# A change to a kernel

A Trainium2 kernel in raw Bass. Each change is traced through the code before it is run; then its result is given, and at the end why.

## The inputs

From the reference program:

~~~python
D_MODEL = 1024
BATCH = 1
SEQ = 256
DEPTH = 2
D_FF = 2816
NORM_EPS = 1e-6
N_BRANCH = 4
GDN_HEADS = 4
GDN_DK = 64
GDN_DV = 64
GDN_CONV = 4
GDN_CHUNK = 64
S5_GROUPS = 16
S5_GROUP_WIDTH = 16
S5_STATE = 64
S5_WIDTH = S5_GROUPS * S5_GROUP_WIDTH
LRU_WIDTH = 256
LRU_BLOCKS = 4
LRU_BLOCK_WIDTH = LRU_WIDTH // LRU_BLOCKS
LRU_CONV = 4
LRU_C = 8.0
RET_HEADS = 4
RET_DK = 64
RET_DV = 64
RET_CHUNK = 128
ROPE_BASE = 10000.0
BRANCH_WIDTH = 256
IN_SPLITS = (
    GDN_HEADS * (2 * GDN_DK + GDN_DV),
    GDN_HEADS * GDN_DV,
    GDN_HEADS,
    GDN_HEADS,
    S5_WIDTH,
    LRU_WIDTH,
    LRU_WIDTH,
    RET_HEADS * RET_DK,
    RET_HEADS * RET_DK,
    RET_HEADS * RET_DV,
    RET_HEADS * RET_DV,
    N_BRANCH * D_MODEL,
)
N_IN = sum(IN_SPLITS)
kernel_name = "hybrid_gdn_s5_rglru_retnet_macaron"
F32 = jnp.float32
~~~

The reference program's inputs, by name, type and shape:

~~~text
x: float32 [1, 256, 1024]
positions: int32 [1, 256]
ffn1_norm: float32 [2, 1024]
ffn1_w_gate: float32 [2, 1024, 2816]
ffn1_w_up: float32 [2, 1024, 2816]
ffn1_w_down: float32 [2, 2816, 1024]
mix_norm: float32 [2, 1024]
w_in: float32 [2, 1024, 6920]
gdn_conv_w: float32 [2, 4, 768]
gdn_a_log: float32 [2, 4]
gdn_dt_bias: float32 [2, 4]
gdn_norm_w: float32 [2, 64]
s5_lambda_re: float32 [2, 16, 64]
s5_lambda_im: float32 [2, 16, 64]
s5_b_re: float32 [2, 16, 64, 16]
s5_b_im: float32 [2, 16, 64, 16]
s5_c_re: float32 [2, 16, 16, 64]
s5_c_im: float32 [2, 16, 16, 64]
s5_d: float32 [2, 16, 16]
s5_log_dt: float32 [2, 16]
s5_w_glu: float32 [2, 256, 256]
s5_b_glu: float32 [2, 256]
lru_conv_w: float32 [2, 4, 256]
lru_conv_b: float32 [2, 256]
lru_w_a: float32 [2, 4, 64, 64]
lru_b_a: float32 [2, 256]
lru_w_i: float32 [2, 4, 64, 64]
lru_b_i: float32 [2, 256]
lru_lambda: float32 [2, 256]
ret_norm_w: float32 [2, 256]
w_branch: float32 [2, 4, 256, 1024]
w_out: float32 [2, 1024, 1024]
ffn2_norm: float32 [2, 1024]
ffn2_w_gate: float32 [2, 1024, 2816]
ffn2_w_up: float32 [2, 1024, 2816]
ffn2_w_down: float32 [2, 2816, 1024]
final_norm: float32 [1024]
~~~

## The kernel

This version passes the check below. Parts that the changes do not touch are left out, as marked.

~~~python
import math
import numpy as np
import concourse.bass as bass
from concourse import mybir
from contextlib import ExitStack
F32 = mybir.dt.float32
F32R = mybir.dt.float32r
ALU = mybir.AluOpType
ACT = mybir.ActivationFunctionType
P = 128
SEQ, DM, DFF, DEPTH = 256, 1024, 2816, 2
KD = DM // P
MF = DFF // P
# ... lines 14 to 16 left out
NST = 8
# ... lines 18 to 21 left out
LEVELS = 6
# ... lines 23 to 40 left out
_at = 0
for _name, _n in [("ident", 128), ("one", 1), ("freq", 1), ("fnorm", 8), ("bo", 128), ("incl", 128),
                  ("lev", 128 * LEVELS), ("perm", 128), ("rmask", 4 * 256)]:
    CCOLS[_name] = (_at, _at + _n)
# ... lines 45 to 50 stand in the diff
def _pieces():
    out = []
    def pair(name):
        out.extend([(f"{name}.0", 8, None), (f"{name}.1", 8, name)])
    def first_two(a, b):
        out.extend((f"{name}.{o}", 8, name if o else None) for o in range(2) for name in (a, b))
    def ffn(f):
        first_two(f"gu{f}_0", f"gu{f}_1")
        for m in range(2, MF):
            pair(f"gu{f}_{m}")
        for j in range(4):
            for o in range(2):
                for n, (a, b) in enumerate(DOWN_K):
                    if j == 3:
                        unit = f"dn{f}_3{'ab'[o]}" if n == 2 else None
                    else:
                        unit = f"dn{f}_{j}" if (o, n) == (1, 2) else None
                    out.append((f"dn{f}_{j}.{3 * o + n}", b - a, unit))
# ... lines 69 to 93 left out
for _name, _n, _ in STREAM:
    PIECE_AT[_name] = _at
    _at += P * P * _n
BY_POOL = [i for i, (_n, _, _) in enumerate(PIECES)
# ... lines 98 to 104 stand in the diff
SIDE = ([("lr", "act"), ("li", "act"), ("l2q", "act"), ("l2k", "act"), ("rowt", "act"), ("eb", "act"),
         ("ktr", "dve"), ("vtr", "dve")]
        + [(n, "dve") for n in ("gb0", "gb1", "kk0", "bb0", "kk1", "bb1", "pq0", "pq1", "qk0", "qk1")]
        + [u for lv in range(LEVELS) for u in
# ... lines 109 to 118 left out
    layer = 0
class Units:
# ... lines 121 to 126 left out
    def bank(self, name):
        return self.banks[self.at(name) % len(self.banks)]
    def ready(self, name):
        return self.at(name) + 1
    def up_to(self, i):
        return sum(1 for _, _, engine in self.order[:i + 1] if engine == self.order[i][2])
    def previous(self, name):
        i = self.at(name) - len(self.banks)
# ... lines 135 to 141 stand in the diff
        base = -(-nc.sbuf_base // 32) * 32
        ctx.enter_context(nc.sbuf_tensor("slab", [P, SLAB + 8], F32))
        place = {"": 0}
        def sb(name, cols, dt=F32, over=None, skip=0):
            if over is None:
# ... lines 147 to 152 left out
        def two(name, n=2, t=SEQ, dt=F32, over=None, skip=0):
            return sb(name, n * t, dt, over, skip)[:].rearrange("p (k t) -> p k t", k=n)
# ... lines 155 to 160 left out
        xh = two("xh", KD, dt=F32R)
        wide = sb("wide", 32 * SEQ)[:].rearrange("p (k t) -> p k t", k=32)
        hh = two("hh", MF, dt=F32R, over="wide")
# ... lines 164 to 167 left out
        qkvp = two("qkvp", 6, SEQ + 3)
        qkv = two("qkv", 6)
        zz, su, ly = two("zz"), two("su"), two("ly")
        lxp = two("lxp", 2, SEQ + 3)
        ret = two("ret", 8)
        rq, rk, rg, rv = (ret[:, 2 * i:2 * i + 2, :] for i in range(4))
        flat8 = two("flat8", 8)
        brh = sb("brh", 8 * SEQ, F32R, over="flat8")[:].rearrange("p (n k t) -> p n k t", n=NB, k=2)
        sb("before_xl", 32)
        xl = two("xl", KD, dt=F32R)
# ... lines 178 to 181 left out
        dec, attn, low, mt = (mats(i) for i in (0, 1, 2, 5))
# ... lines 183 to 185 left out
        lowc = dec
# ... lines 187 to 193 left out
        tmpA, tmpB, tmpC, tmpD, tmpE, tmpF = (two("tmp" + c) for c in "ABCDEF")
        brl = [two("brl0", dt=F32R, over="qkv"), two("brl1", dt=F32R, over="qkv", skip=2 * SEQ),
               two("brl2", dt=F32R, over="egb"), two("brl3", dt=F32R, over="qkv", skip=4 * SEQ)]
        small = sb("small", 176)
        invb = two("invb", 1)[:, 0, :]
        mgh, mgl = (two(f"mg{part}", KD, dt=F32R, over="big", skip=8 * SEQ * i) for i, part in ((1, "h"), (2, "l")))
# ... lines 200 to 205 stand in the diff
        scm = big[:, 16 * SEQ:16 * SEQ + 4 * 384].rearrange("p (h c) -> p h c", h=4)
        psum = [ctx.enter_context(nc.psum_tensor(f"bank{i}", [P, 512], F32)) for i in range(8)]
        main = Units(MAIN, psum[0:3])
# ... lines 209 to 215 stand in the diff
            "raw0", "raw1", "raw2", "high", "low_dve", "low_pool", "part", "main", "main_dve", "main_act", "side", "side_dve", "side_act", *PER_LAYER)}
        per_layer = {}
        def S(name):
            if name in once:
                return once[name]
            if (Now.layer, name) not in per_layer:
                per_layer[Now.layer, name] = nc.alloc_semaphore(f"{name}_{Now.layer}")
            return per_layer[Now.layer, name]
        def since(name, n):
            return once[name], Now.layer * PER_LAYER[name] + n
        def par_(name, a=0, b=None):
            lo, hi = PCOLS[name]
            return par[:, lo + a:(lo + b if b is not None else hi)]
# ... lines 229 to 235 left out
        def halves(ap, n=2):
            return ap.rearrange("p (k t) -> p k t", k=n)
        def over(ap, n):
            return ap.unsqueeze(1).to_broadcast([P, n, ap.shape[-1]])
        ident, bo = cst_("ident"), cst_("bo")
# ... lines 241 to 247 left out
        rms_col, inv_rms = small[:, 172:174], small[:, 174:176]
# ... lines 249 to 268 left out
        def piece_at(name):
            return Now.layer * NP + PIECE_INDEX[name]
# ... lines 271 to 279 left out
        def merged(m):
            return side.banks[2][:, (m % 2) * SEQ:(m % 2 + 1) * SEQ]
        def r32(ap):
            return ap.bitcast(F32)
        highs, lows = [0], [0]
        def sync_first(sp):
            sp.dma_start(cst[:, 0:EARLY], consts[:, 0:EARLY]).then_inc(once["small_loads"], 16)
            sp.dma_start(slot(raw, 0), weight_piece(0)).then_inc(once["raw0"], 16)
            sp.dma_start(par[:, 0:NORMS], layer_params(0)[:, 0:NORMS]).then_inc(S("norms"), 16)
            sp.dma_start(slot(raw, 1), weight_piece(1)).then_inc(once["raw1"], 16)
            sp.dma_start(x[:, 0:4, :], x_in[:, 0:4, :]).then_inc(once["x_load"], 16)
            sp.dma_start(x[:, 4:8, :], x_in[:, 4:8, :]).then_inc(once["x_load2"], 16)
            sp.dma_start(slot(raw, 2), weight_piece(2)).then_inc(once["raw2"], 16)
            sp.dma_start(ropec.bitcast(mybir.dt.int32), positions).then_inc(once["position_load"], 16)
# ... lines 294 to 299 left out
        def sync_layer(sp):
            for i in range(max(Now.layer * NP, RAW_SLOTS), (Now.layer + 1) * NP):
                sp.wait_ge(*low_ready(i - RAW_SLOTS))
                sp.dma_start(slot(raw, i), weight_piece(i)).then_inc(once[f"raw{i % RAW_SLOTS}"], 16)
                if i == 10:
                    sp.dma_start(par[:, NORMS:], layer_params(0)[:, NORMS:]).then_inc(S("par"), 16)
                if i == 16:
# ... lines 307 to 313 stand in the diff
        def tensor_layer(pe):
            mm = nc.tensor.matmul
            def piece(name):
                i = piece_at(name)
# ... lines 318 to 323 left out
            def main_bank(name):
                if main.previous(name):
                    who, taken = main.previous(name)
                    pe.wait_ge(once[f"main_{who}"], taken)
                return main.bank(name)
# ... lines 329 to 333 left out
            def keep_busy(n, bank=4):
                for _ in range(n):
                    mm(psum[bank][:, 0:P], ident, ident, start=True, stop=True)
            def sum_of_first(which):
                pe.wait_ge(S("sq_added"), which + 1)
                for j in range(2):
                    mm(sum_banks[j][:, 0:1], squared[:, 0, j * P:(j + 1) * P], one_col, start=True, stop=False)
            def sum_of_last(which):
                keep_busy(4)
                pe.wait_ge(*since("squares", 5 * which + 5))
# ... lines 344 to 354 stand in the diff
                else:
                    ps = (main_bank(unit) if o == 0 else main.bank(unit))[:, o * SEQ:(o + 1) * SEQ]
# ... lines 357 to 362 stand in the diff
                    if k in at:
                        at[k]()
                    last = product(ps, (wh[:, k, :], wl[:, k, :]), (high[:, k, :], low[:, k, :]), k == 0, k == KD - 1)
                last.then_inc(S("main" if PIECES[PIECE_INDEX[f"{unit}.{o}"]][2] else "part"), 1)
            def pair(unit):
                half(unit, 0)
                half(unit, 1)
            def column_sums():
                pe.wait_ge(once["squares_added"], 2)
                for j in range(2):
                    for k in range(2):
                        last = mm(sum_banks[j][:, 0:1], squared[:, k, j * P:(j + 1) * P], one_col, start=(k == 0), stop=(k == 1))
                last.then_inc(once["sums_in"], 1)
            def late_sums(which):
                sum_of_first(which)
                pe.wait_ge(*since("squares", 5 * which + 5))
                for j in range(2):
# ... lines 380 to 398 stand in the diff
                for k in range(KD):
                    if k in early:
                        early[k]()
                    pe.wait_ge(*arrived(k))
                    for u, ps, (wh, wl) in zip(units, banks, tiles):
                        last = product(ps[:, 0:SEQ], (wh[:, k, :], wl[:, k, :]), (high[:, k, :], low[:, k, :]), k == 0, k == KD - 1)
                        if k == KD - 1:
                            last.then_inc(S("main" if PIECES[PIECE_INDEX[f"{u}.0"]][2] else "part"), 1)
                for u, at in zip(units, (mid, late)):
                    if len(UNIT_PIECES[u]) > 1:
# ... lines 409 to 415 stand in the diff
                    def sums_of_last_layer():
                        Now.layer -= 1
                        late_sums(2)
                        Now.layer += 1
                    first_two(units, scaled, 0, early={6: sums_of_last_layer}, mid={2: lambda: late_inverse(1)})
                else:
                    first_two(units, scaled, 0, late={1: column_sums})
                    late_inverse(1)
                for m in range(2, MF):
                    pair(f"gu{f}_{m}")
                for j in range(4):
                    unit = f"dn{f}_{j}"
                    for o in range(2):
                        if j == 3:
                            ps = main_bank(f"{unit}{'ab'[o]}")[:, 0:SEQ]
                        else:
                            ps = (main_bank(unit) if o == 0 else main.bank(unit))[:, o * SEQ:(o + 1) * SEQ]
                        for n, (k0, k1) in enumerate(DOWN_K):
                            if (j, o, n) == (3, 1, 2) and which_after is not None:
                                sum_of_first(which_after)
                            name = f"{unit}.{3 * o + n}"
                            wh, wl = piece(name)
                            for m in range(k0, k1):
                                if j == 0 and o == 0:
                                    pe.wait_ge(*since("hidden", MF * (f - 1) + m + 1))
                                last = product(ps, (wh[:, m - k0, :], wl[:, m - k0, :]), (hh[:, m, :], hl[:, m, :]),
                                               m == 0, m == MF - 1)
                            last.then_inc(S("main" if PIECES[PIECE_INDEX[name]][2] else "part"), 1)
                if which_after is not None:
                    sum_of_last(which_after)
# ... lines 446 to 457 stand in the diff
            pe.wait_ge(S("lru_conv"), 1)
            xc = tmpA
            for unit, wname in (("lr", "wa"), ("li", "wi")):
                ps = side_bank(unit)
# ... lines 462 to 478 left out
            ps, tiles = main_bank("rv"), [piece("rv.0"), piece("rv.1")]
# ... lines 480 to 528 left out
            def s5_in(s):
# ... lines 530 to 532 left out
                mm(ps[:, SEQ:512], par_("sbi", c, c + P)[r], su[r, s // 4, :], start=True, stop=True).then_inc(S("side"), 1)
# ... lines 534 to 704 left out
        def scalar_layer(act):
            A = nc.scalar.activation
            chain = [0]
            def link(ins):
                chain[0] += 1
                ins.then_inc(S("act"), 1)
                act.wait_ge(S("act"), chain[0])
            split = highs
            def split_to(n):
                for i in range(split[0], min(n, DEPTH * NP)):
                    act.wait_ge(once[f"raw{i % RAW_SLOTS}"], 16 * (i // RAW_SLOTS + 1))
                    if i >= SLOTS:
                        act.wait_ge(*piece_used(i - SLOTS))
                    A(slot(whi, i), slot(raw, i), ACT.Copy).then_inc(once["high"], 1)
                split[0] = max(split[0], n)
            def ahead(unit):
                split_to(last_piece(unit) + 3)
            def squares(which):
                name = ("dn1_", "wo", "dn2_")[which]
                for unit, tiles in ((f"{name}0", slice(0, 2)), (f"{name}1", slice(2, 4)), (f"{name}2", slice(4, 6)),
                                    (f"{name}3a", slice(6, 7)), (f"{name}3b", slice(7, 8))):
                    if tiles.start == 6:
                        split_to(last_piece(f"{name}3") + (4 if name == "wo" else 2))
                    else:
                        split_to(last_piece(unit.rstrip("b")) + (4 if tiles.start == 7 else 5))
# ... lines 730 to 756 stand in the diff
            def high_merged():
                for k in range(KD):
                    split_to(last_piece(f"mg{k}") + 5)
                    act.wait_ge(*since("summed", k + 1))
                    A(mgh[:, k, :], merged(k), ACT.Copy).then_inc(S("sum_high"), 1)
            def stack_masks():
# ... lines 763 to 766 left out
                A(chunk_ident[0:64], ident[0:64, 0:64], ACT.Copy).then_inc(once["masks"], 1)
                A(chunk_ident[64:P], ident[64:P, 64:P], ACT.Copy).then_inc(once["masks"], 1)
            def rms(which):
                act.wait_ge(*since("sums", which + 1))
# ... lines 771 to 778 stand in the diff
                A(hh[:, m, :], tmpC[:, m % 2, :], ACT.Copy).then_inc(S("hh"), 1)
            def silus(f, ms):
                for m in ms:
                    ahead(f"gu{f}_{m}")
                    act.wait_ge(*since("gated", MF * (f - 1) + m + 1))
                    A(tmpB[:, m % 2, :], tmpB[:, m % 2, :], ACT.Silu).then_inc(S(f"silu{f}"), 1)
                    if m:
                        high_hidden(f, m - 1)
                if m == MF - 1:
                    high_hidden(f, m)
            if not Now.layer:
# ... lines 790 to 798 stand in the diff
                split_to(4)
                act.wait_ge(once["pre_pool"], 1)
                A(scratch, eps_col, ACT.Sqrt)
                split_to(5)
# ... lines 803 to 813 left out
            A(ly_, lq, ACT.Exp, scale=-1.0).then_inc(S("pexp"), 1)
# ... lines 815 to 823 left out
            A(sinE, turns_b, ACT.Sin, scale=SIN_SCALE).then_inc(S("tables"), 1)
            split_to(piece_at("dn1_0.4") + 1)
            act.wait_ge(S("tables"), 1)
            A(turns_b, turns_b, ACT.Abs).then_inc(S("tables"), 1)
            split_to(piece_at("dn1_0.5") + 1)
            act.wait_ge(S("tables"), 2)
            A(cosE, turns_b, ACT.Sin, scale=-SIN_SCALE, bias=quarter_col).then_inc(S("tables"), 1)
# ... lines 831 to 842 stand in the diff
            split_to(piece_at("qkv2.0") + 1)
# ... lines 844 to 857 stand in the diff
            A(tmpF[:, 0, :], tmpC[:, 0, :], ACT.Exp)
            for n in range(NCH):
                c = slice(64 * n, 64 * n + 64)
                last = A(tmpF[:, 1, c], tmpC[:, 0, c], ACT.Exp, scale=-1.0, bias=tmpC[:, 0, 64 * n + 63:64 * n + 64])
            last.then_inc(S("egc"), 1)
            def copied(unit, dst):
                ahead(unit)
                act.wait_ge(S("main"), main.ready(unit))
                A(dst, halves(main.bank(unit)[:]), ACT.Identity).then_inc(S("main_act"), 1)
            first_taps(2)
            copied("lx", lxp[:, :, 3:])
            act.wait_ge(S("main_act"), main.taken("lx"))
# ... lines 870 to 876 left out
            A(qkvp[:, :, 3:], qkv, ACT.Tanh, scale=0.5).then_inc(S("conv_t"), 1)
            copied("z", zz)
            act.wait_ge(S("main_act"), main.taken("z"))
            A(tmpE, zz, ACT.Tanh, scale=0.5).then_inc(S("zt"), 1)
            act.wait_ge(S("silu_q"), 1)
            A(mx_sq[:, 0:2, :], qkv[:, 0:2, :], ACT.Square, scale=0.5).then_inc(S("qk_sq"), 1)
            A(mx_sq[:, 2:4, :], qkv[:, 2:4, :], ACT.Square, scale=0.5).then_inc(S("qk_sq"), 1)
            ahead("rq")
            for unit, dst, hb in (("lr", tmpB, hba), ("li", tmpD, hbi)):
                act.wait_ge(S("side"), side.ready(unit))
                A(dst[:, 0, :], side.bank(unit)[:, 0:SEQ], ACT.Tanh, scale=0.5, bias=hb[:, 0:1])
                A(dst[:, 1, :], side.bank(unit)[:, SEQ:512], ACT.Tanh, scale=0.5, bias=hb[:, 1:2]).then_inc(S("side_act"), 1)
            act.wait_ge(S("log_a"), 1)
            A(tmpF, tmpC, ACT.Exp, scale=2.0)
            A(tmpE, tmpC, ACT.Tanh, scale=-1.0).then_inc(S("lru_t"), 1)
# ... lines 892 to 896 left out
            for unit, dst in (("l2q", mx_sq[:, 0:2, :]), ("l2k", mx_sq[:, 2:4, :])):
                act.wait_ge(S("side"), side.ready(unit))
                A(dst, halves(side.bank(unit)[:]), ACT.Sqrt, scale=float(DH), bias=eps_col).then_inc(S("side_act"), 1)
            act.wait_ge(S("lru_q"), 1)
            A(tmpE, tmpE, ACT.Sqrt, scale=0.25).then_inc(S("lru_m"), 1)
# ... lines 902 to 904 left out
            A(tmpD, tmpD, ACT.Tanh, scale=GELU_C).then_inc(S("gelu_t"), 1)
            act.wait_ge(S("side"), side.ready("rowt"))
            A(rowT, halves(side.bank("rowt")[:, 0:SEQ]), ACT.Identity).then_inc(S("side_act"), 1)
            copied("rv", rv)
            def gate(i):
                ahead(f"g{i}")
                act.wait_ge(S("main"), main.ready(f"g{i}"))
                if i == 11:
                    act.wait_ge(*since("s5x", 8))
                if i == 15:
                    act.wait_ge(S("branch2"), 1)
                A(gates[:, 2 * i:2 * i + 2, :], halves(main.bank(f"g{i}")[:]), ACT.Tanh, scale=0.5).then_inc(S("main_act"), 1)
            ahead("g0")
            act.wait_ge(S("side"), side.ready("eb"))
            A(egb, halves(side.bank("eb")[:]), ACT.Exp).then_inc(S("side_act"), 1)
# ... lines 920 to 929 left out
            for lv in range(LEVELS):
                for hp in range(2):
                    act.wait_ge(S("side"), side.ready(f"t{hp}_{lv}"))
                    A(flat(mt if lv else mx)[:, hp, :], side.bank(f"t{hp}_{lv}")[:, 0:256], ACT.Identity).then_inc(S("side_act"), 1)
# ... lines 934 to 937 left out
            A(tmpE, tmpE, ACT.Tanh, scale=GELU_C).then_inc(S("s5gt"), 1)
            act.wait_ge(S("side"), side.ready("u"))
            A(uu, halves(side.bank("u")[:]), ACT.Identity).then_inc(S("side_act"), 1)
            for n in range(2):
                act.wait_ge(S("side"), side.ready(f"w{n}"))
                A(of_chunk(wT, n), of_chunk_bank(f"w{n}"), ACT.Identity).then_inc(S("side_act"), 1)
            gate(11)
            def inter(n):
                act.wait_ge(S("side"), side.ready(f"oi{n}"))
                A(go[:, :, 64 * n:64 * n + 64], halves(side.bank(f"oi{n}")[:, 0:P]), ACT.Identity).then_inc(S("side_act"), 1)
# ... lines 948 to 950 left out
            A(tmpA, rg, ACT.Tanh, scale=0.5).then_inc(S("rgt"), 1)
            inter(2)
            act.wait_ge(S("side"), side.ready("ro"))
            A(tmpB, halves(side.bank("ro")[:]), ACT.Identity).then_inc(S("side_act"), 1)
# ... lines 955 to 957 left out
            act.wait_ge(S("side"), side.ready("glu"))
            A(tmpF[:, 0, :], side.bank("glu")[:, 0:SEQ], ACT.Tanh, scale=0.25, bias=hbg[:, 0:1])
            A(tmpF[:, 1, :], side.bank("glu")[:, SEQ:512], ACT.Tanh, scale=0.25, bias=hbg[:, 1:2]).then_inc(S("side_act"), 1)
            act.wait_ge(S("side_dve"), side.taken("rm"))
            A(tmpC, tmpB, ACT.Square).then_inc(S("ro_sq"), 1)
            act.wait_ge(S("side_dve"), side.taken("oa1"))
            A(tmpD, go, ACT.Square).then_inc(S("go_sq"), 1)
            act.wait_ge(S("side"), side.ready("gs"))
            A(tmpD, halves(side.bank("gs")[:]), ACT.Sqrt, bias=eps_col).then_inc(S("side_act"), 1)
            act.wait_ge(S("side"), side.ready("rv2"))
            A(tmpC, halves(side.bank("rv2")[:]), ACT.Sqrt, bias=eps_col).then_inc(S("side_act"), 1)
# ... lines 969 to 972 left out
            gate(14)
            gate(15)
            high_merged()
# ... lines 976 to 982 stand in the diff
            rms(2)
        def pool_layer(pool):
            tt = nc.gpsimd.tensor_tensor
            def low_parts(names):
                for i in [Now.layer * NP + i for i in BY_POOL if PIECES[i][0].split(".")[0] in names]:
                    pool.wait_ge(once["high"], i + 1)
# ... lines 989 to 995 stand in the diff
                tt(brl[n], src, r32(brh[:, n]), ALU.subtract).then_inc(S(f"branch{n}"), 1)
            def level_blocks(lv):
                for hp in range(2):
# ... lines 999 to 1002 left out
                    else:
                        pool.wait_ge(S("side"), side.ready(f"t{hp}_{lv - 1}"))
                    tt(lowc[:, hp].rearrange("p t j c -> p (t j) c"), low[:, hp].rearrange("p t j c -> p (t j) c"),
                       over(lev[:, lv, 0:64], 4), ALU.mult).then_inc(S("lowc"), 1)
            def s5_back(s):
                ss, xs = (tmpC, tmpD)[s % 2], (tmpE, tmpF)[s % 2]
                pool.wait_ge(*since("s5s", s + 1))
                if s >= 1:
                    pool.wait_ge(*since("s5x", s))
                if s >= 2:
                    pool.wait_ge(*since("s5y", s - 1))
                tt(xs, ss, over(cosE[:, s, :], 2), ALU.mult)
                tt(s5n, ss, over(sinE[:, s, :], 2), ALU.mult).then_inc(S("pool"), 1)
                pool.wait_ge(*since("pool", s + 1))
                tt(xs[:, 0, :], xs[:, 0, :], s5n[:, 1, :], ALU.subtract)
                tt(xs[:, 1, :], xs[:, 1, :], s5n[:, 0, :], ALU.add).then_inc(S("s5x"), 1)
            def add_squares(which):
                for k in range(1, KD - 1):
                    pool.wait_ge(*since("squares", which * 5 + (k // 2 + 1 if k < 6 else 4)))
                    tt(squared[:, 0, :], squared[:, 0, :], squared[:, k, :], ALU.add).then_inc(S("sq_step" if k < KD - 2 else "sq_added"), 1)
                    if k < KD - 2:
                        pool.wait_ge(S("sq_step"), which * (KD - 3) + k)
# ... lines 1025 to 1034 left out
            for hp in range(2):
                pool.wait_ge(*since("lowc", hp + 1))
                tt(my[:, hp].rearrange("p t j c -> p (t j) c"), over(chunk_ident, 4), lowc[:, hp].rearrange("p t j c -> p (t j) c"),
                   ALU.subtract).then_inc(S("y_first"), 1)
            for lv in range(LEVELS):
                if lv + 1 < LEVELS:
                    level_blocks(lv + 1)
                if lv + 2 == LEVELS:
                    pool.wait_ge(*since("lowc", 2 * LEVELS))
# ... lines 1044 to 1055 left out
        def vector_layer(dve):
            V = nc.vector
            chain = [0]
            def link(ins):
                chain[0] += 1
                ins.then_inc(S("dve"), 1)
                dve.wait_ge(S("dve"), chain[0])
            split = lows
            def split_to(n):
                for i in [i for i in range(split[0], min(n, DEPTH * NP)) if i % NP in BY_DVE]:
                    dve.wait_ge(once["high"], i + 1)
                    V.tensor_tensor(slot(wlo, i), slot(raw, i), r32(slot(whi, i)), ALU.subtract).then_inc(S("low_dve"), 1)
                split[0] = max(split[0], n)
# ... lines 1069 to 1090 stand in the diff
            def low_hidden(f, m):
                dve.wait_ge(*since("hh", MF * (f - 1) + m + 1))
                V.tensor_tensor(hl[:, m, :], tmpC[:, m % 2, :], r32(hh[:, m, :]), ALU.subtract).then_inc(S("hidden"), 1)
            def hidden(f, m):
                dve.wait_ge(S(f"silu{f}"), m + 1)
                if m >= 2:
                    dve.wait_ge(*since("hidden", MF * (f - 1) + m - 1))
                V.tensor_tensor(tmpC[:, m % 2, :], tmpB[:, m % 2, :], main.bank(f"gu{f}_{m}")[:, SEQ:512], ALU.mult).then_inc(S("main_dve"), 1)
            def up(f, ms):
# ... lines 1100 to 1106 stand in the diff
                        hidden(f, m - 1)
                    if m >= 2:
                        low_hidden(f, m - 2)
                if m == MF - 1:
                    hidden(f, m)
                    low_hidden(f, m - 1)
                    low_hidden(f, m)
            def down(name, scale, low=None, between=None):
                for j in range(4):
                    if j < 3:
                        split_to(last_piece(f"{name}{j}") + 4)
                    else:
                        split_to(last_piece(f"{name}3") + (3 if name == "wo" else 1))
                    for unit, tiles in ((f"{name}{j}", slice(2 * j, 2 * j + 2)),) if j < 3 else ((f"{name}3a", slice(6, 7)), (f"{name}3b", slice(7, 8))):
                        if tiles.start == 7:
                            split_to(last_piece(f"{name}3") + 4)
                        n = tiles.stop - tiles.start
                        dve.wait_ge(S("main"), main.ready(unit))
                        ps = halves(main.bank(unit)[:, 0:n * SEQ], n)
                        if name == "wo":
                            V.scalar_tensor_tensor(x[:, tiles, :], ps, scale, x[:, tiles, :], ALU.mult, ALU.add).then_inc(S("main_dve"), 1)
                        else:
                            link(V.scalar_tensor_tensor(ps, ps, scale, over(invb, n), ALU.mult, ALU.mult))
                            V.tensor_tensor(x[:, tiles, :], x[:, tiles, :], ps, ALU.add).then_inc(S("main_dve"), 1)
                        if j < 3:
                            split_to(last_piece(unit) + 5)
                        elif tiles.start == 6:
                            split_to(last_piece(f"{name}3") + (4 if name == "wo" else 2))
                        if low:
                            low(range(tiles.start, tiles.stop))
                    if between and j == 1:
                        between()
            def rope_turns():
# ... lines 1140 to 1151 left out
            if not Now.layer:
# ... lines 1153 to 1161 left out
                V.reciprocal(inv_rms, rms_col).then_inc(once["inv_in"], 1)
# ... lines 1163 to 1172 left out
                link(V.tensor_scalar(sm["n1"], sm["th"], 1.0 / TWO_PI, quarter, ALU.mult, ALU.add))
                link(V.tensor_scalar(sm["n1"], sm["n1"], ROUND, -ROUND, ALU.add, ALU.add))
                link(V.scalar_tensor_tensor(r, sm["n1"], -PI_C[0], sm["th"], ALU.mult, ALU.add))
                link(V.scalar_tensor_tensor(r, sm["n1"], -PI_C[1], r, ALU.mult, ALU.add))
                link(V.scalar_tensor_tensor(r, sm["n1"], -PI_C[2], r, ALU.mult, ALU.add))
# ... lines 1178 to 1265 left out
            link(V.scalar_tensor_tensor(ci, ci, -1.0, c2, ALU.mult, ALU.subtract))
            turn_tables(0)
            turn_tables(1)
            for m in range(13, MF):
# ... lines 1270 to 1280 stand in the diff
            for n in range(NCH):
                c = slice(64 * n, 64 * n + 64)
                last = V.tensor_tensor_scan(tmpC[:, 0, c], cst_("one").to_broadcast([P, 64]), tmpC[:, 1, c], 0.0, ALU.mult, ALU.add)
            last.then_inc(S("gc"), 1)
            split_to(piece_at("lx.0"))
# ... lines 1286 to 1321 left out
            V.scalar_tensor_tensor(qkv, qkvp[:, :, 3:], 1.0, qkv, ALU.add, ALU.mult).then_inc(S("silu_q"), 1)
# ... lines 1323 to 1334 left out
            dve.wait_ge(S("main_act"), main.taken("ly"))
# ... lines 1336 to 1351 left out
            V.scalar_tensor_tensor(qkv[:, 2:4, :], qkv[:, 2:4, :], 0.5, mx_sq[:, 2:4, :], ALU.mult, ALU.mult).then_inc(S("k_normed"), 1)
            dve.wait_ge(S("k_normed"), 1)
            split_to(piece_at("g1.0") + 1)
            dve.wait_ge(S("side"), side.ready("ktr"))
# ... lines 1356 to 1413 left out
                V.tensor_tensor_scan(ss[:, 0, :], mag, tmpA[:, 0, :], 0.0, ALU.mult, ALU.add).then_inc(S("s5s"), 1)
# ... lines 1415 to 1524 left out
            def gated(m):
# ... lines 1526 to 1531 left out
                V.tensor_tensor(merged(m), a[:, 0, :], b[:, 1, :], ALU.add).then_inc(S("summed"), 1)
            def low_merged(m):
                dve.wait_ge(*since("sum_high", m + 1))
                V.tensor_tensor(mgl[:, m, :], merged(m), r32(mgh[:, m, :]), ALU.subtract).then_inc(S("merged"), 1)
# ... lines 1536 to 1542 left out
                    V.scalar_tensor_tensor(t, gbr[:, 2 * ab:2 * ab + 2, m, :], 1.0, halves(main.bank(unit)[:]), ALU.add, ALU.mult).then_inc(S("main_dve"), 1)
# ... lines 1544 to 1603 left out
def _weight_pieces(a, l):
    def tiles(w):
# ... lines 1606 to 1608 left out
    def pair(name, w):
        for o in range(w.shape[1]):
            out[f"{name}.{o}"] = w[:, o]
# ... lines 1612 to 1622 left out
    ba = np.zeros((DM, P), np.float32)
# ... lines 1624 to 1626 left out
    pair("ba", tiles(ba))
    for i in range(3):
        pair(f"qkv{i}", tiles(col["qkv"][:, 256 * i:256 * i + 256]))
# ... lines 1630 to 1644 left out
    this, after = _weight_pieces(a, l), _weight_pieces(a, (l + 1) % DEPTH)
# ... lines 1646 to 1740 left out
~~~

## The check

Each version is built for the chip and then run in the instruction-level simulator with its race detector on. The run must end, and the outputs must be finite and agree with the reference within bounds. A version can fail by a data race, a semaphore race, a deadlock, NaN or inf, wrong values, a read of memory that it has not written, or a refusal by the build. The simulator fills memory that was never written with NaN and refuses most reads of bytes that still belong to an earlier tile.

## Change 1, to the kernel above

~~~diff
--- before.py
+++ after.py
@@ -45,6 +45,7 @@
     _at += _n
 NCST = _at
 EARLY = CCOLS["bo"][0]
+LATE_PROJ = ["ba", "qkv0", "qkv1"]
 PROJ = ["ba", "qkv0", "qkv1", "qkv2", "lx", "ly", "su", "z", "rq", "rk", "rg", "rv"]
 SLAB = 53152
 DOWN_K = [(0, 8), (8, 15), (15, 22)]
@@ -98,7 +99,7 @@
            if _n.startswith("mg") or _n in [f"g{_k}.1" for _k in range(11, 16)] + ["wo0.0", "wo1.0"]]
 BY_DVE = [i for i in range(len(PIECES)) if i not in BY_POOL]
 MAIN = ([(f"gu1_{m}", "dve") for m in range(MF)] + [(f"dn1_{j}", "dve") for j in ("0", "1", "2", "3a", "3b")]
-        + [("invm", "dve")] + [(n, "act") for n in PROJ] + [(f"g{i}", "act") for i in range(16)]
+        + [(n, "dve" if n in LATE_PROJ else "act") for n in PROJ] + [(f"g{i}", "act") for i in range(16)]
         + [(f"mg{m}{ab}", "dve") for m in range(KD) for ab in "ab"] + [(f"wo{i}", "dve") for i in ("0", "1", "2", "3a", "3b")]
         + [(f"gu2_{m}", "dve") for m in range(MF)] + [(f"dn2_{j}", "dve") for j in ("0", "1", "2", "3a", "3b")])
 LEVEL_UNITS = [()] + [("xy",)] * (LEVELS - 2) + [("ty",)]
@@ -135,7 +136,7 @@
         return (self.order[i][2], self.up_to(i)) if i >= 0 else None
     def taken(self, name):
         return self.up_to(self.at(name))
-PER_LAYER = {"xf": KD - 1, "xh": 3 * KD, "scaled": 2 * KD, "gated": 2 * MF, "inverse": 2, "inv_copied": 2, "hh": 2 * MF, "hidden": 2 * MF, "squares": 15, "sums": 3, "rms": 3, "inv_rms": 3, "normed_dve": KD // 2, "normed_pool": KD // 2, "lowc": 2 * LEVELS, "sum_high": KD, "summed": KD, "merged": KD, "s5s": NST, "s5x": NST, "s5y": NST, "pool": NST}
+PER_LAYER = {"xf": KD, "xh": 4 * KD, "scaled": 3 * KD, "gated": 2 * MF, "inverse": 3, "inv_copied": 3, "hh": 2 * MF, "hidden": 2 * MF, "squares": 15, "sums": 3, "rms": 3, "inv_rms": 3, "normed_dve": KD // 2, "normed_pool": KD // 2, "lowc": 2 * LEVELS, "sum_high": KD, "summed": KD, "merged": KD, "s5s": NST, "s5x": NST, "s5y": NST, "pool": NST}
 def trunk(nc, weights, params, consts, positions, x_in, y_out):
     ctx = ExitStack()
     with ctx:
@@ -200,6 +201,7 @@
         ropec, ropes = two("ropec", 1)[:, 0, :], two("ropes", 1)[:, 0, :]
         mx_sq = big[:, 32 * P:40 * P].rearrange("p (k t) -> p k t", k=4)
         turns_a, turns_b = flat8, ret
+        xrh, xrl = two("xrh", KD, dt=F32R, over="ret"), two("xrl", KD, dt=F32R, over="qkv")
         squared = flat8
         s5n = lxp[:, :, 3:]
         go = ly
@@ -209,7 +211,7 @@
         side = Units(SIDE, psum[3:7])
         ybank = psum[7]
         sum_banks = psum[6:8]
-        inv_bank = psum[5]
+        inv_bank, norm_bank = psum[5], psum[4]
         once = {n: nc.alloc_semaphore(n) for n in (
             "small_loads", "masks", "position_load", "x_load", "x_load2", "tables_load", "pre_dve", "remainders",
             "squares_in", "squares_added", "sums_in", "rms_in", "inv_in", "pre_act", "pre_pool", "fin_dve", "fin_pe", "stored",
@@ -307,7 +309,7 @@
                     sp.dma_start(cst[:, EARLY:], consts[:, EARLY:]).then_inc(once["tables_load"], 16)
                 if Now.layer + 1 < DEPTH and i == piece_at("dn2_0.0"):
                     sp.wait_ge(*since("hh", MF + MF // 2))
-                    sp.wait_ge(*since("scaled", 2 * KD))
+                    sp.wait_ge(*since("scaled", 3 * KD))
                     Now.layer += 1
                     sp.dma_start(par[:], layer_params(Now.layer)).then_inc(S("par"), 16)
                     Now.layer -= 1
@@ -344,11 +346,6 @@
                 for j in range(2):
                     last = mm(sum_banks[j][:, 0:1], squared[:, KD - 1, j * P:(j + 1) * P], one_col, start=False, stop=True)
                 last.then_inc(S("sums"), 1)
-            def inverse_norms(norm):
-                ps = main_bank(f"inv{norm}")
-                for j in range(2):
-                    last = mm(ps[:, j * P:(j + 1) * P], inv_rms[:, j:j + 1].to_broadcast([P, P]), ident, start=True, stop=True)
-                last.then_inc(S("main"), 1)
             def half(unit, o, at={}):
                 if f"{unit}{'ab'[o]}" in main.names:
                     ps = main_bank(f"{unit}{'ab'[o]}")[:, 0:SEQ]
@@ -357,6 +354,8 @@
                 wh, wl = piece(f"{unit}.{o}")
                 if unit.startswith("wo"):
                     high, low = mgh, mgl
+                elif unit in LATE_PROJ:
+                    high, low = xrh, xrl
                 else:
                     high, low = xh, xl
                 for k in range(KD):
@@ -380,19 +379,23 @@
                     last = mm(sum_banks[j][:, 0:1], squared[:, KD - 1, j * P:(j + 1) * P], one_col, start=False, stop=True)
                 last.then_inc(S("sums"), 1)
             def late_inverse(f):
-                if f == 2:
+                if f == "m":
+                    pe.wait_ge(*since("inv_rms", 1))
+                elif f == 2:
                     pe.wait_ge(*since("inv_rms", 2))
                 elif Now.layer:
                     pe.wait_ge(*since("inv_rms", 0))
                 else:
                     pe.wait_ge(once["inv_in"], 1)
                 for j in range(2):
+                    if f == "m":
+                        mm(norm_bank[:, j * P:(j + 1) * P], inv_rms[:, j:j + 1].to_broadcast([P, P]), ident, start=True, stop=True)
                     last = mm(inv_bank[:, j * P:(j + 1) * P], inv_rms[:, j:j + 1].to_broadcast([P, P]), ident, start=True, stop=True)
                 last.then_inc(once["inverse"], 1)
             def norm_tile(k):
                 return since("normed_pool" if k % 2 else "normed_dve", k // 2 + 1)
             def first_two(units, arrived, wait, bank=4, early={}, mid={}, late={}):
-                high, low = (mgh, mgl) if units[0] == "wo0" else (xh, xl)
+                high, low = {"wo0": (mgh, mgl), "ba": (xrh, xrl)}.get(units[0], (xh, xl))
                 banks = [main_bank(u) for u in units]
                 keep_busy(wait, bank)
                 tiles = [piece(f"{u}.0") for u in units]
@@ -409,7 +412,7 @@
                         half(u, 1, at)
             def ffn(f, which_after):
                 units = [f"gu{f}_0", f"gu{f}_1"]
-                scaled = lambda k: since("scaled", KD * (f - 1) + k + 1)
+                scaled = lambda k: since("scaled", 2 * KD * (f - 1) + k + 1)
                 if f == 2:
                     first_two(units, scaled, 0, early={6: lambda: late_sums(1)}, mid={2: lambda: late_inverse(2)})
                 elif Now.layer:
@@ -446,12 +449,13 @@
             if not Now.layer:
                 pe.wait_ge(once["small_loads"], 16)
                 keep_busy(24)
-            ffn(1, 0)
-            keep_busy(3)
-            pe.wait_ge(*since("inv_rms", 1))
-            inverse_norms("m")
-            first_two(["ba", "qkv0"], norm_tile, 7)
-            for unit in PROJ[2:8]:
+            ffn(1, None)
+            first_two(["ba", "qkv0"], lambda k: since("scaled", KD + k + 1), 0,
+                      early={5: lambda: late_sums(0)}, late={2: lambda: late_inverse("m")})
+            pair("qkv1")
+            half("qkv2", 0, {k: lambda k=k: pe.wait_ge(*norm_tile(k)) for k in range(KD)})
+            half("qkv2", 1)
+            for unit in PROJ[4:8]:
                 pair(unit)
             pe.wait_ge(S("par"), 16)
             pe.wait_ge(once["tables_load"], 16)
@@ -730,27 +734,26 @@
                     if tiles.start == 7:
                         A(scratch, eps_col, ACT.Sqrt)
                     act.wait_ge(S("main_dve"), main.taken(unit))
+                    if which == 0:
+                        high_scaled(xrh, "nm", range(tiles.start, tiles.stop))
                     if which == 1:
-                        high_scaled("n2", range(tiles.start, tiles.stop))
+                        high_scaled(xh, "n2", range(tiles.start, tiles.stop))
                     if which == 2 and Now.layer + 1 < DEPTH:
                         Now.layer += 1
                         act.wait_ge(S("par"), 16)
-                        high_scaled("n1", range(tiles.start, tiles.stop))
+                        high_scaled(xh, "n1", range(tiles.start, tiles.stop))
                         Now.layer -= 1
                     A(squared[:, tiles, :], x[:, tiles, :], ACT.Square).then_inc(S("squares"), 1)
                     if unit == "dn1_2" and not Now.layer:
                         act.wait_ge(once["remainders"], 1)
                         A(ropes, tmpD[:, 0, :], ACT.Sin)
                         A(ropec, tmpD[:, 1, :], ACT.Sin).then_inc(once["pre_act"], 1)
-            def high_scaled(wname, ks):
+            def high_scaled(dst, wname, ks):
                 for k in ks:
-                    A(xh[:, k, :], x[:, k, :], ACT.Identity, scale=par_(wname, k, k + 1)).then_inc(S("xh"), 1)
-            def high_inputs(norm):
+                    A(dst[:, k, :], x[:, k, :], ACT.Identity, scale=par_(wname, k, k + 1)).then_inc(S("xh"), 1)
+            def high_inputs():
                 for k in range(KD):
-                    if k < KD - 1:
-                        act.wait_ge(*since("xf", k + 1))
-                    else:
-                        act.wait_ge(S("main_dve"), main.taken(f"inv{norm}"))
+                    act.wait_ge(*since("xf", k + 1))
                     A(xh[:, k, :], flat8[:, k, :], ACT.Copy).then_inc(S("xh"), 1)
                     if k % 4 == 3:
                         split_to(split[0] + 1)
@@ -771,8 +774,8 @@
                 for j in range(2):
                     last = A(rms_col[:, j:j + 1], sum_banks[j][:, 0:1], ACT.Sqrt, bias=eps_col, scale=1.0 / DM)
                 last.then_inc(S("rms"), 1)
-            def copy_inverse(f):
-                act.wait_ge(*since("inverse", f))
+            def copy_inverse(n):
+                act.wait_ge(*since("inverse", n))
                 A(invb, inv_bank[:, 0:SEQ], ACT.Identity).then_inc(S("inv_copied"), 1)
             def high_hidden(f, m):
                 act.wait_ge(S("main_dve"), main.taken(f"gu{f}_{m}"))
@@ -790,9 +793,9 @@
                 split_to(2)
                 act.wait_ge(S("norms"), 16)
                 act.wait_ge(once["x_load"], 16)
-                high_scaled("n1", range(0, 4))
+                high_scaled(xh, "n1", range(0, 4))
                 act.wait_ge(once["x_load2"], 16)
-                high_scaled("n1", range(4, 8))
+                high_scaled(xh, "n1", range(4, 8))
                 split_to(3)
                 for j in range(2):
                     A(squared[:, 4 * j:4 * j + 4, :], x[:, 4 * j:4 * j + 4, :], ACT.Square).then_inc(once["squares_in"], 1)
@@ -831,12 +834,14 @@
             if not Now.layer:
                 stack_masks()
             squares(0)
+            split_to(split[0] + 1)
             rms(0)
-            high_inputs("m")
+            split_to(split[0] + 1)
+            copy_inverse(2)
+            high_inputs()
             split_to(piece_at("qkv1.0") + 1)
-            act.wait_ge(S("main"), main.ready("ba"))
-            A(tmpB[:, 0, :], main.bank("ba")[:, 0:SEQ], ACT.Identity, bias=par_("dtb")).then_inc(S("main_act"), 1)
-            act.wait_ge(S("main_act"), main.taken("ba"))
+            act.wait_ge(S("main_dve"), main.taken("ba"))
+            link(A(tmpB[:, 0, :], tmpB[:, 0, :], ACT.Identity, bias=par_("dtb")))
             link(A(tmpF[:, 0, :], tmpB[:, 0, :], ACT.Abs))
             split_to(piece_at("qkv1.1") + 1)
             link(A(tmpF[:, 0, :], tmpF[:, 0, :], ACT.Exp, scale=-1.0))
@@ -844,14 +849,19 @@
             A(tmpF[:, 1, :], tmpF[:, 0, :], ACT.Ln, bias=1.0).then_inc(S("ln1p"), 1)
             A(tmpB[:, 1, :], tmpB[:, 0, :], ACT.Tanh, scale=0.5).then_inc(S("ln1p"), 1)
             def first_taps(i):
-                act.wait_ge(S("main_act"), main.taken(f"qkv{i}"))
+                if i < 2:
+                    act.wait_ge(S("main_dve"), main.taken(f"qkv{i}"))
+                    act.wait_ge(S("main"), main.ready("qkv1"))
+                else:
+                    act.wait_ge(S("main_act"), main.taken(f"qkv{i}"))
                 for t in (2 * i, 2 * i + 1):
                     last = A(qkv[:, t, :], qkvp[:, t, 0:SEQ], ACT.Identity, scale=par_("gconv", t, t + 1))
                 last.then_inc(S("taps"), 1)
             for i in range(3):
                 ahead(f"qkv{i}")
-                act.wait_ge(S("main"), main.ready(f"qkv{i}"))
-                A(qkvp[:, 2 * i:2 * i + 2, 3:], halves(main.bank(f"qkv{i}")[:]), ACT.Identity).then_inc(S("main_act"), 1)
+                if i == 2:
+                    act.wait_ge(S("main"), main.ready(f"qkv{i}"))
+                    A(qkvp[:, 2 * i:2 * i + 2, 3:], halves(main.bank(f"qkv{i}")[:]), ACT.Identity).then_inc(S("main_act"), 1)
                 if i:
                     first_taps(i - 1)
             act.wait_ge(S("gc"), 1)
@@ -976,7 +986,7 @@
             squares(1)
             split_to(split[0] + 1)
             rms(1)
-            copy_inverse(2)
+            copy_inverse(3)
             silus(2, range(MF))
             squares(2)
             split_to(split[0] + 1)
@@ -989,7 +999,7 @@
                     tt(slot(wlo, i), slot(raw, i), r32(slot(whi, i)), ALU.subtract).then_inc(S("low_pool"), 1)
             def low_inputs():
                 for k in range(1, KD, 2):
-                    pool.wait_ge(*since("xh", KD + k + 1))
+                    pool.wait_ge(*since("xh", 2 * KD + k + 1))
                     tt(xl[:, k, :], flat8[:, k, :], r32(xh[:, k, :]), ALU.subtract).then_inc(S("normed_pool"), 1)
             def low_branch(n, src):
                 pool.wait_ge(S("branch_high"), {2: 1, 1: 2}[n])
@@ -1069,22 +1079,23 @@
             def ahead(unit):
                 split_to(last_piece(unit) + 3)
             def low_scaled(f, wname, ks):
+                high, low = (xrh, xrl) if f == "m" else (xh, xl)
                 for k in ks:
-                    dve.wait_ge(*since("xh", 2 * KD * (f - 1) + k + 1))
-                    V.scalar_tensor_tensor(xl[:, k, :], x[:, k, :], par_(wname, k, k + 1), r32(xh[:, k, :]), ALU.mult, ALU.subtract).then_inc(S("scaled"), 1)
+                    dve.wait_ge(*since("xh", KD * {1: 0, "m": 1, 2: 3}[f] + k + 1))
+                    V.scalar_tensor_tensor(low[:, k, :], x[:, k, :], par_(wname, k, k + 1), r32(high[:, k, :]), ALU.mult, ALU.subtract).then_inc(S("scaled"), 1)
             def low_input(k):
                 if k % 2 == 0:
-                    dve.wait_ge(*since("xh", KD + k + 1))
+                    dve.wait_ge(*since("xh", 2 * KD + k + 1))
                     V.tensor_tensor(xl[:, k, :], flat8[:, k, :], r32(xh[:, k, :]), ALU.subtract).then_inc(S("normed_dve"), 1)
             def inverted(which):
                 dve.wait_ge(*since("rms", which + 1))
                 V.reciprocal(inv_rms, rms_col).then_inc(S("inv_rms"), 1)
-            def normed(norm, wname):
-                dve.wait_ge(S("main"), main.ready(f"inv{norm}"))
-                ps = main.bank(f"inv{norm}")
+            def normed(wname, n):
+                dve.wait_ge(*since("inverse", n))
                 for k in range(KD):
-                    last = V.scalar_tensor_tensor(flat8[:, k, :], x[:, k, :], par_(wname, k, k + 1), ps[:, 0:SEQ], ALU.mult, ALU.mult)
-                    last.then_inc(*((S("xf"), 1) if k < KD - 1 else (S("main_dve"), 1)))
+                    if k == 4:
+                        split_to(piece_at("qkv1.1") + 1)
+                    V.scalar_tensor_tensor(flat8[:, k, :], x[:, k, :], par_(wname, k, k + 1), norm_bank[:, 0:SEQ], ALU.mult, ALU.mult).then_inc(S("xf"), 1)
                     if k >= 2:
                         low_input(k - 2)
                 low_input(KD - 2)
@@ -1100,7 +1111,7 @@
                 for m in ms:
                     ahead(f"gu{f}_{m}")
                     if m == 0:
-                        dve.wait_ge(*since("inv_copied", f))
+                        dve.wait_ge(*since("inv_copied", {1: 1, 2: 3}[f]))
                     dve.wait_ge(S("main"), main.ready(f"gu{f}_{m}"))
                     V.tensor_tensor(tmpB[:, m % 2, :], main.bank(f"gu{f}_{m}")[:, 0:SEQ], invb, ALU.mult).then_inc(S("gated"), 1)
                     if m:
@@ -1270,11 +1281,20 @@
                 up(1, [m])
                 for part in {16: (5, 6), 17: (7,), 18: (8,), 19: (9, 10), 20: (11,), 21: ()}.get(m, (m - 11,)):
                     turn_tables(part)
-            down("dn1_", 0.5, between=None if Now.layer else rope_turns)
+            down("dn1_", 0.5, low=lambda ks: low_scaled("m", "nm", ks), between=None if Now.layer else rope_turns)
+            split_to(piece_at("qkv1.0") + 1)
             inverted(0)
-            normed("m", "nm")
-            split_to(piece_at("qkv1.1") + 1)
+            normed("nm", 2)
+            dve.wait_ge(*since("inv_copied", 2))
+            dve.wait_ge(S("main"), main.ready("ba"))
+            V.tensor_tensor(tmpB[:, 0, :], main.bank("ba")[:, 0:SEQ], invb, ALU.mult).then_inc(S("main_dve"), 1)
             split_to(piece_at("qkv2.0") + 1)
+            def late_evicted(i):
+                dve.wait_ge(S("main"), main.ready(f"qkv{i}"))
+                V.tensor_tensor(qkvp[:, 2 * i:2 * i + 2, 3:], halves(main.bank(f"qkv{i}")[:]), over(invb, 2), ALU.mult).then_inc(S("main_dve"), 1)
+            late_evicted(0)
+            split_to(piece_at("qkv2.1") + 1)
+            late_evicted(1)
             dve.wait_ge(S("ln1p"), 1)
             link(V.scalar_tensor_tensor(tmpC[:, 1, :], tmpB[:, 0, :], 0.0, tmpF[:, 1, :], ALU.max, ALU.add))
             link(V.tensor_scalar(tmpC[:, 1, :], tmpC[:, 1, :], nega, None, ALU.mult))
~~~

### Trace

1. The diff in order.
   - `LATE_PROJ` is added; `invm` leaves MAIN, and ba, qkv0, qkv1 become "dve" units.
   - PER_LAYER: xf 8, xh 32, scaled 24, inverse 3, inv_copied 3.
   - `xrh` is laid over `ret` and `xrl` over `qkv`; `norm_bank` is psum[4].
   - sync waits scaled 3*KD.
   - PE: `inverse_norms` goes; `half`, `late_inverse`, `first_two`, `ffn` and the layer body change.
   - ACT: `high_scaled(dst, ...)`, `high_inputs`, `copy_inverse(2)`, the ba and qkv evictions, `first_taps`.
   - Pool: the xh offset in `low_inputs`.
   - DVE: `low_scaled`, `normed`, `up`, and the evictions of ba, qkv0 and qkv1.

2. Counts of xh. ACT increments, in order, n1 (1-8), nm (9-16), `high_inputs` (17-24), n2 (25-32); n1 of the next layer gives 33-40, which is layer 1's 32+1..8. `low_scaled` waits KD*{0,1,3}+k+1 = 1.., 9.., 25..; `low_input` and pool wait 17... All match. Scaled: n1 1-8, nm 9-16, n2 17-24. PE waits 2*KD*(f-1)+k+1 (1.. and 17..) and KD+k+1 (9..). sync waits 24, the whole layer. xf has eight increments and `high_inputs` waits k+1. Nothing is off by a block.

3. Counts of inverse. PE issues `late_inverse(1)`, ("m"), (2), giving 1, 2, 3. ACT copies at 2 and 3 as printed, and the first call's number is unchanged. DVE `up` waits inv_copied 1 for f=1 and 3 for f=2. `late_inverse("m")` waits inv_rms 1, incremented by `inverted(0)`; (2) waits 2. The next layer's first inverse waits since(...,0), that is 3 more. These agree.

4. MAIN order. gu1 is 0-21, dn1 22-26, ba 27, qkv0 28, qkv1 29, qkv2 30. With three banks the previous users are 24 (dn1_2), 25 (dn1_3a), 26 (dn1_3b), 27 (ba), all taken by DVE. DVE's main_dve increments run dn1_3b, ba, qkv0, qkv1, in unit order. ACT's first main_act increment is now qkv2, then lx. ba has one piece and so no second half; `late` is paired with the second unit and lands on qkv0's second half, where {2: ...} fires at k=2. Its last product there increments main. Order holds.

5. Can the early sums deadlock? PE at k=5 of ba/qkv0 runs `late_sums(0)`, which needs sq_added and squares 5. ACT gives squares after main_dve of dn1_3b, which needs only PE's finished dn1_3b and DVE's `down`. DVE's `low_scaled("m")` waits xh, which ACT increments before each Square. The pieces needed are ba.0, qkv0.0 and qkv0.1 = L+1..L+3, with L the last dn1_3 piece. ACT splits through L+3 before the dn1_3b wait, and DVE's split_to(L+4) covers the same. The rope branch: ACT waits `remainders` after dn1_2, and DVE emits `rope_turns` at j==1 after its low parts, which need only dn1_0 and dn1_1. No cycle.

6. Can `inverted` or `normed` deadlock? DVE's `split_to(piece_at("qkv1.0") + 1)` needs high of L+4. ACT does that in `split_to(split[0] + 1)` straight after squares(0), before rms(0). The raw load of L+4 needs the low of L+1, already done. ACT's next +1 (L+5) needs raw after low L+2, also done, and a slot freed by PE. SLOTS is in a left-out line, but PE can finish ba.0 and qkv0.0 without rms(0), so even three slots would do. DVE then waits inverse 2, which PE reaches at qkv0.1 k=2 with qkv0.1 already split.
   `normed` at k=4 needs high L+5, which ACT made before `copy_inverse(2)`. `high_inputs` splits L+6 after k=3, which needs low L+3 (done), and L+7 after k=7, which needs low L+4 (done). DVE's `low_input(k - 2)` waits only for an xh whose xf was already issued. Later DVE wants high L+7 and L+8; both exist by k=7. DVE waits for ln1p only after both `late_evicted` calls, and ACT's ln1p needs only main_dve of ba. This closes.

7. PSUM. `norm_bank` is bank 4, `inv_bank` bank 5: DVE reads 4 while ACT reads 5, so no shared bank. Could PE write bank 4 while DVE reads it? `first_two` has wait 0 here, and `keep_busy(3)` and `keep_busy(7)` are gone. The following units qkv1, qkv2, lx, ly, su, z use banks 0-2. Side order in layer 0 is lr on 3, li on 4, and in layer 1 `l2q` falls on 4; both `li` and `l2q` follow `pe.wait_ge(S("lru_conv"), 1)`, which stands on lx, evicted by ACT after `high_inputs` has seen xf 8. So bank 4's readers are done. Bank 5's earlier reader, copy_inverse(1), precedes rms(0) on ACT, on which inv_rms depends. The two start=True matmuls per bank fill disjoint columns and accumulate nothing. The increment is on the last matmul, and the Trainium skill's PSUM page has matmuls completing in program order.

8. `xrl` is 8*256 columns while qkv is 6*256. Does it run over something live? The next allocation is `zz`, 512 columns, exactly tiles 6 and 7. zz is written by `copied("z", zz)` after PE's z, itself after qkv1. The qkv taps are the early writers: `first_taps` waits `main.ready("qkv1")` for i<2, so PE has finished reading xrl; i=2 follows later. brl0, brl1 and brl3 in qkv were read by the previous layer's matmuls, long before. Whether the left-out `sb` checks an overlay's length is not printed.

9. `xrh` over `ret`, eight tiles, fits. turns_b is also ret: DVE's `turn_tables` writes precede `down` on DVE, and ACT waits main_dve of dn1_0 before writing. ACT's own `cosE` read of turns_b is covered by that same wait on main_dve of dn1_0, since DVE's `split_to` in `down` has by then waited for `high` of copies that ACT issues after it, and the Abs write was waited for through tables 2. Left-out lines might use ret or qkv as scratch; none printed does so in that interval.

10. invb. Its old value is last read by DVE's `down`, before `inverted(0)`, and the rewrite hangs on that chain. DVE waits inv_copied 2 before ba, qkv0 and qkv1. The next rewrite is after rms(1). tmpB: DVE writes ba times invb, ACT waits main_dve of ba, adds dtb with `link`, then reads; bias after scaling keeps the value. qkvp 0-3 is written by DVE, and ACT waits main_dve before the taps. Each new DVE product has one PSUM input at most, and the slices match in shape.

11. qkv2 and later use xh/xl, with norm_tile waits at each k of the first half, so the normalised tiles arrive before use; gu1's reads of xh are past, through main. flat8 is rewritten by `normed` only after the sums have been read, since inverse 2 follows rms(0). nm is in par: the columns covered by `NORMS` are not printed, while the pre-layer work also takes parameters before dn1.

12. Forecast: no printed line fails. The riskiest new access is `xrl` spilling from qkv into zz and being overwritten by the taps; `act.wait_ge(S("main"), main.ready("qkv1"))` closes it. What remains is left-out scratch use and the overlay helper. A pass is expected.

Verdict before the run: it passes the check (chance of passing: 77 in 100).

### Result

The version passed the check. It also gave the right result on a Trainium2 chip.

## Why change 1 passed

A near version failed with a data race:

~~~text
PsumBankConflict: PSUM bank conflict (core 0): Activation READ(bank5) and the earlier DVE READ(bank5) both use PSUM bank 5, partitions 0-31, and nothing orders them: the earlier instruction is DVE instruction #271 and engine Activation is only synchronized with DVE instructions through #268.
[cut]
~~~

From that version to this one:

~~~diff
--- before.py
+++ after.py
@@ -212,5 +212,5 @@
         ybank = psum[7]
         sum_banks = psum[6:8]
-        inv_bank = psum[5]
+        inv_bank, norm_bank = psum[5], psum[4]
         once = {n: nc.alloc_semaphore(n) for n in (
             "small_loads", "masks", "position_load", "x_load", "x_load2", "tables_load", "pre_dve", "remainders",
@@ -389,4 +389,6 @@
                     pe.wait_ge(once["inv_in"], 1)
                 for j in range(2):
+                    if f == "m":
+                        mm(norm_bank[:, j * P:(j + 1) * P], inv_rms[:, j:j + 1].to_broadcast([P, P]), ident, start=True, stop=True)
                     last = mm(inv_bank[:, j * P:(j + 1) * P], inv_rms[:, j:j + 1].to_broadcast([P, P]), ident, start=True, stop=True)
                 last.then_inc(once["inverse"], 1)
@@ -1094,5 +1096,5 @@
                     if k == 4:
                         split_to(piece_at("qkv1.1") + 1)
-                    V.scalar_tensor_tensor(flat8[:, k, :], x[:, k, :], par_(wname, k, k + 1), inv_bank[:, 0:SEQ], ALU.mult, ALU.mult).then_inc(S("xf"), 1)
+                    V.scalar_tensor_tensor(flat8[:, k, :], x[:, k, :], par_(wname, k, k + 1), norm_bank[:, 0:SEQ], ALU.mult, ALU.mult).then_inc(S("xf"), 1)
                     if k >= 2:
                         low_input(k - 2)
~~~

The place that could most easily have broken is the second inverse norm. After `late_inverse("m")` two engines want it at once. ACT copies it with `A(invb, inv_bank[:, 0:SEQ], ACT.Identity)`, and DVE's `normed` reads it eight times as an operand. ACT's copy and the first three of `normed`'s reads wait only for `inverse`, and nothing orders one against the other.

The PSUM page of the Trainium skill says that two engines on one bank and quadrant collide, reads against reads included. The rule thus stands in a skill page, and the message enforces it.

In the near version `normed` read `inv_bank[:, 0:SEQ]`, so both readers were on psum[5]. The message names an Activation read and an earlier DVE read of bank 5, unordered; likely these are `copy_inverse(2)` and one of `normed`'s reads, since the differing lines move exactly that DVE operand.

Here `inv_bank, norm_bank = psum[5], psum[4]` separates them. PE writes the broadcast into both banks, and since matmuls complete in program order, the one increment on the last `inv_bank` product covers both. Bank 4 is free meanwhile: the `keep_busy` calls around this norm are removed or given 0, and the layer's side units, `li` on bank 4 in layer 0 and `l2q` in layer 1 among them, come after `lru_conv`.

The trace in hindsight. The forecast was right. Step 7 decided it: "DVE reads 4 while ACT reads 5, so no shared bank", with the increment on the last matmul.

One false step is in 6: "Later DVE wants high L+7 and L+8; both exist by k=7". By that step's own count qkv1.0 is L+4, so DVE's `split_to` calls for qkv2.0 and qkv2.1 want L+6 and L+7. Those two are what `high_inputs` has split by k=7, while L+8 is not split by then. The conclusion that the chain closes still stands. Recounted, the other values hold: `xh` 32, `scaled` 24, `inverse` 3, MAIN indices 27 to 30 for ba to qkv2.

Steps 5, 6, 8, 9 and 11 rested partly on left-out lines: `SLOTS`, the `sb` overlay, other uses of `ret` and `qkv`, and the `NORMS` columns. The pass settles those doubts for the simulator; the chip run adds a right result.

To carry over. When a broadcast in PSUM gains a second reader on another engine, check whether both wait only for the producer; if so, two reads of one bank and quadrant still conflict unless they are ordered or given separate banks.
